# RMS-norm broadcast rebuilt as a masked copy plus one ones-matmul, with the context norm's roots, the wdkv weight split and the VectorE issue order rearranged to suit

A Trainium2 kernel in Tile, reviewed for correctness before it was run.

## The reference

~~~python
import math
import jax
import jax.numpy as jnp
from jax import lax
import numpy as np
D_MODEL = 1024
BATCH = 1
SEQ = 512
DEPTH = 2
GRID_W = 64
CTX_LEN = 256
N_MIXERS = 2
N_MLA = (DEPTH + 1) // 2
N_HYENA = DEPTH // 2
MLA_HEADS = 16
QK_NOPE = 64
QK_ROPE = 32
QK_DIM = QK_NOPE + QK_ROPE
V_HEAD = 64
Q_LORA = 512
KV_LORA = 256
ROPE_THETA = 10000.0
Q_BLOCK = 128
HY_BANDS = 16
HY_POS_DIM = 1 + 2 * HY_BANDS
HY_FILTER_HIDDEN = 64
HY_DECAY_SLOW = math.log(100.0) / 1.5
HY_DECAY_FAST = math.log(100.0) / 0.3
HY_FILTER_INIT = 0.02
D_FF = 2816
EPS = 1e-6
F32 = jnp.float32
kernel_name = 'hybrid_mla_hyena_prefix_dit'
def rmsnorm(x, g):
    xf = x.astype(F32)
    y = xf * lax.rsqrt(jnp.mean(xf * xf, axis=-1, keepdims=True) + EPS)
    return (y * g.astype(F32)).astype(x.dtype)
def modulate(h, shift, scale):
    return h * (1 + scale) + shift
def dwconv3(x, w, b):
    xp = jnp.pad(x, ((0, 0), (1, 1), (0, 0)))
    return xp[:, :-2] * w[0] + xp[:, 1:-1] * w[1] + xp[:, 2:] * w[2] + b
def axial_rope_tables(rows):
    row = jnp.repeat(jnp.arange(rows, dtype=F32), GRID_W)
    col = jnp.tile(jnp.arange(GRID_W, dtype=F32), rows)
    half = QK_ROPE // 2
    inv_freq = ROPE_THETA ** (-jnp.arange(0, half, 2, dtype=F32) / half)
    ang_r = row[:, None] * inv_freq
    ang_c = col[:, None] * inv_freq
    ang = jnp.concatenate([ang_r, ang_r, ang_c, ang_c], axis=-1)
    return jnp.cos(ang), jnp.sin(ang)
def apply_axial_rope(x, cos, sin):
    q = QK_ROPE // 4
    xf = x.astype(F32)
    rot = jnp.concatenate([-xf[..., q:2 * q], xf[..., :q], -xf[..., 3 * q:], xf[..., 2 * q:3 * q]], axis=-1)
    return (xf * cos + rot * sin).astype(x.dtype)
def mla_queries(h, w_dq, g_q, w_uq, cos, sin):
    B, L, _ = h.shape
    cq = rmsnorm(h @ w_dq, g_q)
    q = (cq @ w_uq).reshape(B, L, MLA_HEADS, QK_DIM)
    q_nope, q_pe = q[..., :QK_NOPE], q[..., QK_NOPE:]
    if cos is not None:
        q_pe = apply_axial_rope(q_pe, cos[None, :, None, :], sin[None, :, None, :])
    return jnp.concatenate([q_nope, q_pe], axis=-1)
def mla_keys_values(h, w_dkv, g_kv, w_uk, w_uv, cos, sin):
    B, L, _ = h.shape
    kv = h @ w_dkv
    ckv = rmsnorm(kv[..., :KV_LORA], g_kv)
    k_pe = kv[..., KV_LORA:]
    if cos is not None:
        k_pe = apply_axial_rope(k_pe, cos[None], sin[None])
    k_nope = (ckv @ w_uk).reshape(B, L, MLA_HEADS, QK_NOPE)
    v = (ckv @ w_uv).reshape(B, L, MLA_HEADS, V_HEAD)
    k_pe = jnp.broadcast_to(k_pe[:, :, None, :], (B, L, MLA_HEADS, QK_ROPE))
    return jnp.concatenate([k_nope, k_pe], axis=-1), v
def block_attention(q, k, v):
    B, Lq, H, dk = q.shape
    nblk = Lq // Q_BLOCK
    scale = 1.0 / math.sqrt(dk)
    qb = q.reshape(B, nblk, Q_BLOCK, H, dk).transpose(1, 0, 2, 3, 4)
    def one_block(qblk):
        s = jnp.einsum('bqhd,bkhd->bhqk', qblk, k).astype(F32) * scale
        p = jax.nn.softmax(s, axis=-1).astype(v.dtype)
        return jnp.einsum('bhqk,bkhd->bqhd', p, v)
    o = lax.map(one_block, qb)
    return o.transpose(1, 0, 2, 3, 4).reshape(B, Lq, H * v.shape[-1])
def hyena_pos_features(L):
    t = jnp.linspace(0.0, 1.0, L, dtype=F32)
    w = 2.0 * math.pi * jnp.arange(L, dtype=F32) / L
    f = jnp.linspace(1e-4, HY_BANDS - 1, HY_BANDS, dtype=F32)
    z = jnp.concatenate([t[:, None], jnp.cos(w[:, None] * f), -jnp.sin(w[:, None] * f)], axis=-1)
    return t, z
def hyena_filters(L, f_w1, f_b1, f_freq1, f_w2, f_b2, f_freq2, f_w3, decay):
    t, z = hyena_pos_features(L)
    h = jnp.sin(f_freq1.astype(F32) * (z @ f_w1.astype(F32) + f_b1.astype(F32)))
    h = jnp.sin(f_freq2.astype(F32) * (h @ f_w2.astype(F32) + f_b2.astype(F32)))
    h = h @ f_w3.astype(F32)
    window = jnp.exp(-t[:, None] * jnp.abs(decay.astype(F32))[None, :])
    d = h.shape[1] // 2
    return h[:, :d] * window, h[:, d:] * window
def two_sided_fftconv(u, h_fwd, h_bwd):
    L = u.shape[1]
    filt = jnp.concatenate([h_fwd, jnp.zeros((1, h_fwd.shape[1]), F32), h_bwd[1:][::-1]], axis=0)
    filt_f = jnp.fft.rfft(filt, n=2 * L, axis=0)
    u_f = jnp.fft.rfft(u.astype(F32), n=2 * L, axis=1)
    y = jnp.fft.irfft(u_f * filt_f[None], n=2 * L, axis=1)[:, :L]
    return y.astype(u.dtype)
def hyena_mixer(u, w_in, b_in, conv_w, conv_b, f_w1, f_b1, f_freq1, f_w2, f_b2, f_freq2, f_w3, decay, d_bias, w_out, b_out):
    L = u.shape[1]
    z = dwconv3(u @ w_in + b_in, conv_w, conv_b)
    x1, x2, v = jnp.split(z, 3, axis=-1)
    h_fwd, h_bwd = hyena_filters(L, f_w1, f_b1, f_freq1, f_w2, f_b2, f_freq2, f_w3, decay)
    v = v * x2
    y = (two_sided_fftconv(v, h_fwd, h_bwd) + v * d_bias) * x1
    return y @ w_out + b_out
def conv_ffn(h, w_up, conv_w, conv_b, w_down):
    z = dwconv3(h @ w_up, conv_w, conv_b)
    a, g = jnp.split(z, 2, axis=-1)
    return (jax.nn.silu(g) * a) @ w_down
def setup_inputs(seed: int = 0) -> dict:
    key = jax.random.key(seed)
    ks = jax.random.split(key, 40)
    D = D_MODEL
    def nrm(i, shape, scale):
        return jax.random.normal(ks[i], shape, F32) * scale
    def gain(i, shape):
        return 1.0 + nrm(i, shape, 0.05)
    decay_base = jnp.linspace(HY_DECAY_SLOW, HY_DECAY_FAST, D, dtype=F32)
    return {
        'x': nrm(0, (BATCH, SEQ, D), 1.0),
        'c': nrm(1, (BATCH, D), 1.0),
        'ctx': nrm(2, (BATCH, CTX_LEN, D), 1.0),
        'c_ctx': nrm(3, (D,), 1.0),
        'mod_w': nrm(4, (DEPTH, D, 6 * D), D ** -0.5),
        'mod_b': nrm(5, (DEPTH, 6 * D), 0.02),
        'norm_mix_g': gain(6, (DEPTH, D)),
        'norm_ffn_g': gain(7, (DEPTH, D)),
        'mla_w_dq': nrm(8, (N_MLA, D, Q_LORA), D ** -0.5),
        'mla_g_q': gain(9, (N_MLA, Q_LORA)),
        'mla_w_uq': nrm(10, (N_MLA, Q_LORA, MLA_HEADS * QK_DIM), Q_LORA ** -0.5),
        'mla_w_dkv': nrm(11, (N_MLA, D, KV_LORA + QK_ROPE), D ** -0.5),
        'mla_g_kv': gain(12, (N_MLA, KV_LORA)),
        'mla_w_uk': nrm(13, (N_MLA, KV_LORA, MLA_HEADS * QK_NOPE), KV_LORA ** -0.5),
        'mla_w_uv': nrm(14, (N_MLA, KV_LORA, MLA_HEADS * V_HEAD), KV_LORA ** -0.5),
        'mla_w_o': nrm(15, (N_MLA, MLA_HEADS * V_HEAD, D), (MLA_HEADS * V_HEAD) ** -0.5),
        'hy_w_in': nrm(16, (N_HYENA, D, 3 * D), D ** -0.5),
        'hy_b_in': nrm(17, (N_HYENA, 3 * D), 0.02),
        'hy_conv_w': nrm(18, (N_HYENA, 3, 3 * D), 3 ** -0.5),
        'hy_conv_b': nrm(19, (N_HYENA, 3 * D), 0.02),
        'hy_f_w1': nrm(20, (N_HYENA, HY_POS_DIM, HY_FILTER_HIDDEN), HY_POS_DIM ** -0.5),
        'hy_f_b1': nrm(21, (N_HYENA, HY_FILTER_HIDDEN), 0.1),
        'hy_f_freq1': gain(22, (N_HYENA, HY_FILTER_HIDDEN)),
        'hy_f_w2': nrm(23, (N_HYENA, HY_FILTER_HIDDEN, HY_FILTER_HIDDEN), HY_FILTER_HIDDEN ** -0.5),
        'hy_f_b2': nrm(24, (N_HYENA, HY_FILTER_HIDDEN), 0.1),
        'hy_f_freq2': gain(25, (N_HYENA, HY_FILTER_HIDDEN)),
        'hy_f_w3': nrm(26, (N_HYENA, HY_FILTER_HIDDEN, 2 * D), HY_FILTER_INIT),
        'hy_decay': decay_base[None, :] * (1.0 + nrm(27, (N_HYENA, D), 0.05)),
        'hy_d_bias': nrm(28, (N_HYENA, D), 1.0),
        'hy_w_out': nrm(29, (N_HYENA, D, D), D ** -0.5),
        'hy_b_out': nrm(30, (N_HYENA, D), 0.02),
        'ffn_w_up': nrm(31, (DEPTH, D, 2 * D_FF), D ** -0.5),
        'ffn_conv_w': nrm(32, (DEPTH, 3, 2 * D_FF), 3 ** -0.5),
        'ffn_conv_b': nrm(33, (DEPTH, 2 * D_FF), 0.02),
        'ffn_w_down': nrm(34, (DEPTH, D_FF, D), D_FF ** -0.5),
        'final_g': gain(35, (D,)),
    }
def reference(x, c, ctx, c_ctx, mod_w, mod_b, norm_mix_g, norm_ffn_g,
              mla_w_dq, mla_g_q, mla_w_uq, mla_w_dkv, mla_g_kv, mla_w_uk, mla_w_uv, mla_w_o,
              hy_w_in, hy_b_in, hy_conv_w, hy_conv_b, hy_f_w1, hy_f_b1, hy_f_freq1, hy_f_w2, hy_f_b2,
              hy_f_freq2, hy_f_w3, hy_decay, hy_d_bias, hy_w_out, hy_b_out,
              ffn_w_up, ffn_conv_w, ffn_conv_b, ffn_w_down, final_g):
    L = x.shape[1]
    ROWS = L // GRID_W
    cos, sin = axial_rope_tables(ROWS)
    silu_c = jax.nn.silu(c)
    silu_cc = jax.nn.silu(c_ctx)
    h_ctx = ctx
    for i in range(DEPTH):
        last = i == DEPTH - 1
        j = i // N_MIXERS
        mod_x = silu_c @ mod_w[i] + mod_b[i]
        mod_c = silu_cc @ mod_w[i] + mod_b[i]
        sh1, sc1, g1, sh2, sc2, g2 = [m[:, None, :] for m in jnp.split(mod_x, 6, axis=-1)]
        csh1, csc1, cg1, csh2, csc2, cg2 = jnp.split(mod_c, 6, axis=-1)
        hx = modulate(rmsnorm(x, norm_mix_g[i]), sh1, sc1)
        if i % N_MIXERS == 0:
            hc = modulate(rmsnorm(h_ctx, norm_mix_g[i]), csh1, csc1)
            qx = mla_queries(hx, mla_w_dq[j], mla_g_q[j], mla_w_uq[j], cos, sin)
            kx, vx = mla_keys_values(hx, mla_w_dkv[j], mla_g_kv[j], mla_w_uk[j], mla_w_uv[j], cos, sin)
            kc, vc = mla_keys_values(hc, mla_w_dkv[j], mla_g_kv[j], mla_w_uk[j], mla_w_uv[j], None, None)
            ox = block_attention(qx, jnp.concatenate([kc, kx], axis=1), jnp.concatenate([vc, vx], axis=1))
            x = x + g1 * (ox @ mla_w_o[j])
            if not last:
                qc = mla_queries(hc, mla_w_dq[j], mla_g_q[j], mla_w_uq[j], None, None)
                oc = block_attention(qc, kc, vc)
                h_ctx = h_ctx + cg1 * (oc @ mla_w_o[j])
        else:
            hy = (hy_w_in[j], hy_b_in[j], hy_conv_w[j], hy_conv_b[j], hy_f_w1[j], hy_f_b1[j], hy_f_freq1[j],
                  hy_f_w2[j], hy_f_b2[j], hy_f_freq2[j], hy_f_w3[j], hy_decay[j], hy_d_bias[j],
                  hy_w_out[j], hy_b_out[j])
            x = x + g1 * hyena_mixer(hx, *hy)
            if not last:
                hc = modulate(rmsnorm(h_ctx, norm_mix_g[i]), csh1, csc1)
                h_ctx = h_ctx + cg1 * hyena_mixer(hc, *hy)
        ffn = (ffn_w_up[i], ffn_conv_w[i], ffn_conv_b[i], ffn_w_down[i])
        x = x + g2 * conv_ffn(modulate(rmsnorm(x, norm_ffn_g[i]), sh2, sc2), *ffn)
        if not last:
            h_ctx = h_ctx + cg2 * conv_ffn(modulate(rmsnorm(h_ctx, norm_ffn_g[i]), csh2, csc2), *ffn)
    return rmsnorm(x, final_g)
_drawn_inputs = setup_inputs
def setup_inputs(seed=0):
    import zlib
    import numpy as np
    out = dict(_drawn_inputs(seed))
    spreads = {}
    factors = {'mla_g_q': 8.0,
     'mla_g_kv': 2.673,
     'hy_b_out': 8.0,
     'ffn_conv_b': 2.853,
     'hy_b_in': 2.741,
     'hy_f_freq2': 2.695}
    for name, (base, spread) in spreads.items():
        noise = np.random.default_rng([zlib.crc32(name.encode()), seed]).standard_normal(out[name].shape)
        drawn = base * np.exp(spread * noise) if base else spread * noise
        out[name] = jnp.asarray(drawn.astype(out[name].dtype))
    for name, factor in factors.items():
        out[name] = (out[name] * factor).astype(out[name].dtype)
    return out
~~~

## The kernel before

This version passed the check below.

Parts that the change does not touch are left out, as marked.

~~~python
import math
from contextlib import ExitStack
import concourse.bass as bass
import concourse.tile as tile
from concourse import mybir
from concourse._compat import with_exitstack
F32 = mybir.dt.float32
F32R = mybir.dt.float32r
I32 = mybir.dt.int32
AF = mybir.ActivationFunctionType
ALU = mybir.AluOpType
AX = mybir.AxisListType
PSUM = bass.MemoryType.PSUM
DRAM = bass.MemoryType.DRAM
P = 128
D = 1024
NC = D // P
T = 512
TC = 256
TK = T + TC
HEADS = 16
DFF = 2816
NE = 2
HK = 6
NFF = DFF // P
NFH = NFF // 2
EPS = 1e-6
ATT_SCALE = 1.0 / math.sqrt(96.0)
VEC = [
# ... lines 30 to 37 left out
VOFF = {}
# ... lines 39 to 42 left out
NV = _o
CST = [("ident", 128), ("tneg", 4), ("sgn", 1), ("perm", 128)]
COFF = {}
# ... lines 46 to 49 left out
NCST = _o
NCP = COFF["perm"][0]
@with_exitstack
def hybrid_kernel(ctx, tc, A, out):
# ... lines 54 to 59 left out
    lane = {"after": None, "since": None}
    def mm(*args, **kw):
        i = nc.tensor.matmul(*args, **kw)
        in_order(lane["after"], i)
# ... lines 64 to 73 left out
    gp = ctx.enter_context(tc.tile_pool(name="gp", bufs=1, side="right"))
    wp = ctx.enter_context(tc.tile_pool(name="wp", bufs=2, side="right"))
    hp = ctx.enter_context(tc.tile_pool(name="hp", bufs=1, side="left"))
    dr = ctx.enter_context(tc.tile_pool(name="dr", bufs=1, space=DRAM))
    psum = [None, 0, 0]
    def in_order(prev, cur):
        if prev is not None:
            info = mybir.DependencyInfo(mybir.DependencyClass.NoSync, mybir.DependencyReason.DATA)
            tc.add_manual_dep(cur.ins, prev.ins.name, info, reason="issue order")
        return cur
    def pst(name):
        return psum[0].tile([P, 512], F32, tag="ps", name=name, bufs=psum[1])
    def pso(name):
        return psum[0].tile([P, 512], F32, tag="o", name=name, bufs=psum[2])
    def psum_pool(stack, name, n, o=2):
        psum[:] = [stack.enter_context(tc.tile_pool(name=name, bufs=1, space=PSUM, reuse_waits="tile")), n, o]
    vec = gp.tile([P, NV], F32, name="vec")
    cst = gp.tile([P, NCP], F32, name="cst")
    fw = wp.tile([P, 2048], F32, tag="wr", name="fw", bufs=3)
# ... lines 93 to 105 left out
    ident_r = gp.tile([P, P], F32R, name="ident_r")
    perm_r = gp.tile([P, P], F32R, name="perm_r")
    nc.gpsimd.tensor_copy(out=ident_r, in_=ident)
    ones = gp.tile([P, 64], F32, name="ones")
    nc.gpsimd.memset(ones, 1.0)
    pick = {}
    def make_pick(pool):
        t = pick[0] = pool.tile([P, 4, P], F32, name="pick")
        nc.gpsimd.memset(t, 0.0)
        for g in range(4):
            nc.gpsimd.memset(t[32 * g:32 * g + 1, g, :], 1.0)
    modc = gp.tile([P, 2, 48, 2], F32, name="modc")
    gsc = gp.tile([P, 5, 8], F32, name="gsc")
    hcc = gp.tile([P, 3, 24], F32, name="hcc")
    sc = gp.tile([P, 8], F32, name="sc")
    fspec = dr.tile([4, 2, P, 2, 2, 256], F32, name="fspec")
    xspill = dr.tile([P, NC, T], F32, name="xspill")
    hpar = {}
    hi_of = lambda t, out: nc.scalar.copy(out=out, in_=t)
    def split_w(src, n):
        wr = wp.tile([P, 2048], F32, tag="wr", name="wr", bufs=3)
        dma(out=wr[:, :n], in_=src)
        wh = wp.tile([P, 2048], F32R, tag="wh", name="wh", bufs=2)
        wl = wp.tile([P, 2048], F32R, tag="wl", name="wl", bufs=2)
        for a in range(0, n, 1024):
            c = slice(a, min(a + 1024, n))
            nc.scalar.copy(out=wh[:, c], in_=wr[:, c])
            vtt(out=wl[:, c], in0=wr[:, c], in1=wh[:, c], op=ALU.subtract)
        return wh, wl
    def wcols(w, kc, cols):
        return w[:, :kc * cols].rearrange("p (k m) -> p k m", m=cols)
    def mm3(ps, ah, al, bh, bl, first, last):
        mm(ps, lhsT=ah, rhs=bh, start=first, stop=False)
        mm(ps, lhsT=ah, rhs=bl, start=False, stop=False)
        return mm(ps, lhsT=al, rhs=bh, start=False, stop=last)
    def gemm(jobs, rh, rl, nk, parts=(slice(None),), halfway=None):
        for i, c in enumerate(parts):
            for group in (jobs,) if i == 0 else (jobs[:2], jobs[2:]):
                for k in range(nk):
                    for ps, wh, wl, c0 in group:
                        m = mm3(ps[:, c], wh[:, k, c0:c0 + P], wl[:, k, c0:c0 + P], rh(k)[:, c], rl(k)[:, c],
                                k == 0, k == nk - 1)
                    if halfway and k == nk // 2 - 1:
                        halfway(m)
    class Mods:
# ... lines 151 to 154 left out
        def load(self, k0, pool, tag, bufs):
            l, u, n, k = k0
            w = pool.tile([P, 2048], F32, tag=tag, name="mw", bufs=bufs)[:, :n * 1024]
            dma(out=w, in_=A["modw"][l, k * P:(k + 1) * P, u * 1024:(u + n) * 1024])
            return w
        def rows(self, lhsT, w, n, first, last):
            if first:
                self.p = psum[0].tile([P, 512], F32, tag="m", name="modp", bufs=1)
            c = n * 256
            for g in range(4):
                m = mm(self.p[32 * g:32 * g + 32, :c], lhsT=lhsT, rhs=w[:, g * c:(g + 1) * c], start=first, stop=last)
                in_order(self.gate, m)
            return m
        def columns(self, l, u, n, ns, pool):
            nj = 2 * n
            ev = pool.tile([P, 512], F32, tag="sq", name="ev", bufs=2)[:, :nj * P]
# ... lines 171 to 178 left out
            vtt(out=mo, in0=qv, in1=mb.broadcast_to([P, 4, nj, ns]), op=ALU.add)
        def step_pe(self, n, ws, pool, ahead=0):
            m = None
            for _ in range(min(n, len(self.todo))):
# ... lines 183 to 189 left out
        def flush(self):
            self.finish()
            if self.due:
# ... lines 193 to 195 left out
                self.ready = group
        def finish(self):
            if self.ready:
                l, u, n, pool = self.ready
                self.ready = None
                self.columns(l, u, n, 1, pool)
        def step(self, n, pool, bufs, after):
# ... lines 203 to 206 left out
            for _ in range(min(n, len(self.todo))):
# ... lines 208 to 210 left out
                if k == 0:
                    self.acc = pool.tile([P, 2048], F32, tag="macc", name="macc", bufs=2)[:, :n * 1024]
# ... lines 213 to 224 left out
    class Norm:
        def __init__(self, n, nt, dim, tmp, halves=1):
            self.n, self.nt, self.dim, self.tmp = n, nt, dim, tmp
            self.nh, self.nth = halves, nt // halves
# ... lines 229 to 232 left out
        def square(self, name):
            return self.tmp.tile([P, min(self.nt, 4) * P], F32, tag="sq", name=name, bufs=2)
        def flush(self, lag=0):
            while self.due and self.due[0][0] <= self.n_add - lag:
                self.colsum(*self.due.pop(0)[1:])
        def colsum(self, src, h, first, last):
            w = self.nth * 32
            for g in range(4):
# ... lines 241 to 244 left out
        def add(self, xj, h=None):
# ... lines 246 to 253 left out
            if j == 0 and n > 2:
                self.acc = self.tmp.tile([P, self.nt * P], F32, tag="sqa", name="sqa", bufs=1)
                act(out=self.acc, in_=xj, func=AF.Square)
                return
            if self.nt > 4:
                w = self.nt * 64
                sqs = [self.square("sq")[:, :w] for _ in range(2)]
                for i, t in enumerate(sqs):
                    c = slice(i * w, i * w + w)
                    vtt(out=t, in0=xj[:, c], in1=xj[:, c], op=ALU.mult)
                self.due.append((self.n_add, sqs, 0, j == 0, j == n - 1))
                return
            sq = self.square("sq")[:, :w * len(hs)]
            if j < n - 1 and n > 2:
                act(out=sq, in_=xj, func=AF.Square)
                acc = self.acc[:, hs[0] * w:hs[-1] * w + w]
                nc.gpsimd.tensor_tensor(out=acc, in0=acc, in1=sq, op=ALU.add)
                if j == n - 2:
                    for i in hs:
                        self.due.append((self.n_add, self.acc[:, i * w:(i + 1) * w], i, True, False))
                return
            vtt(out=sq, in0=xj, in1=xj, op=ALU.mult)
            for i, q in enumerate(hs):
                self.due.append((self.n_add, sq[:, i * w:(i + 1) * w], q, j == 0, j == n - 1))
        def roots(self, h=0, after=None, mm_after=None):
            if mm_after is not None:
                self.last = [mm_after] * self.nh
            self.flush()
            w = self.nth * 32
            v = self.square("rsq")
            vv, y = v[:, :w], v[:, w:2 * w]
            t_ = v[:, 2 * w:3 * w] if w <= P else self.square("rsq2")[:, :w]
            in_order(after, vts(out=vv, in0=self.cols[h][:, :w], scalar1=1.0 / self.dim, scalar2=EPS, op0=ALU.mult,
                                op1=ALU.add))
            vts(out=y.bitcast(I32), in0=vv.bitcast(I32), scalar1=-0.5, scalar2=float(0x5F3759DF), op0=ALU.mult,
                op1=ALU.add)
            for _ in range(3):
                stt(out=t_, in0=y, scalar=-0.5, in1=y, op0=ALU.mult, op1=ALU.mult)
                vtt(out=t_, in0=t_, in1=vv, op=ALU.mult)
                stt(out=y, in0=t_, scalar=1.5, in1=y, op0=ALU.add, op1=ALU.mult)
            return y
        def finish(self, bc, h=0, after=None, mm_after=None, y=None):
            if y is None:
                y = self.roots(h, after, mm_after)
            w = self.nth * 32
            n = 4 // len(bc)
            for g in range(4):
                b = bc[g // n][:, (g % n) * w:(g % n + 1) * w]
                in_order(mm_after, mm(b, lhsT=pick[0][:, g, :], rhs=y, start=True, stop=True))
    def rstd_bc(chunks, nt, dim, tmp, bc, after=None):
        nm = Norm(len(chunks), nt, dim, tmp)
        for xj in chunks:
            nm.add(xj)
        nm.finish(bc, 0, after)
    def modulated(xj, gs, bc, sh, hi, lo, tmp, n):
        t = tmp.tile([P, n], F32, tag="hx", name="hx", bufs=2)
        stt(out=t, in0=xj, scalar=gs, in1=bc, op0=ALU.mult, op1=ALU.mult)
        act(out=hi, in_=t, func=AF.Identity, bias=sh, scale=1.0)
        return stt(out=lo, in0=t, scalar=sh, in1=hi, op0=ALU.add, op1=ALU.subtract)
    def scaled(xj, g, bc, hi, lo, tmp, n):
        t = tmp.tile([P, n], F32, tag="hx", name="hx", bufs=2)
        stt(out=t, in0=xj, scalar=g, in1=bc, op0=ALU.mult, op1=ALU.mult)
        nc.scalar.copy(out=hi, in_=t)
        vtt(out=lo, in0=t, in1=hi, op=ALU.subtract)
    def conv3(p, z, w0, w1, w2, b):
        act(out=z, in_=p, func=AF.Identity, bias=b, scale=w1)
        stt(out=z[:, 1:T], in0=p[:, 0:T - 1], scalar=w0, in1=z[:, 1:T], op0=ALU.mult, op1=ALU.add)
        stt(out=z[:, 0:T - 1], in0=p[:, 1:T], scalar=w2, in1=z[:, 0:T - 1], op0=ALU.mult, op1=ALU.add)
    def new_h(name):
        hh = hp.tile([P, NC, T], F32R, tag="hh", name=name + "h")
        hl = hp.tile([P, NC, T], F32R, tag="hl", name=name + "l")
        return hh, hl
    TH = (slice(0, T // 2), slice(T // 2, T))
    class ToH:
        def __init__(self, x, nm, slot, l, shw, tmp, name):
            self.x, self.nm, self.tmp, self.name = x, nm, tmp, name
            self.slot, self.l, self.shw = slot, l, shw
            self.cuts = TH if nm.nh == 2 else (slice(0, T),)
            self.n = T // nm.nh
            self.bc = []
        def prep(self, mm_after=None, y=None):
            i = len(self.bc)
            self.bc.append(pso("bc")[:, :self.n])
            self.nm.finish([self.bc[i]], i, None, mm_after, y)
        def run(self):
            while len(self.bc) < len(self.cuts):
                self.prep()
            hh, hl = new_h(self.name)
# ... lines 342 to 346 left out
    def sin_of(ps, b, f, pool, outs, n):
        a = pool.tile([P, T], F32, tag="ff", name="sa", bufs=2)[:, :n]
        r = pool.tile([P, T], F32, tag="ff", name="sn", bufs=2)[:, :n]
# ... lines 350 to 360 left out
    def load_dft(pool, src, shape, tag, bufs, name, sub=vtt):
        raw = pool.tile([P] + shape, F32, tag=tag, name="dftraw", bufs=bufs)
        dma(out=raw, in_=src)
        hi = pool.tile([P] + shape, F32R, name=name + "h")
        lo = pool.tile([P] + shape, F32R, name=name + "l")
# ... lines 366 to 368 left out
    def filter_phase(early, between, mods):
        with tc.tile_pool(name="fp", bufs=1, side="left", reuse_waits="tile") as fp:
            w3 = wp.tile([P, D], F32, tag="wr", name="w3", bufs=3)
            w3h = fp.tile([P, D], F32R, name="w3h")
            w3l = fp.tile([P, D], F32R, name="w3l")
            db = fp.tile([P, D], F32, name="db")
            dec = fp.tile([P, D], F32, name="dec")
# ... lines 376 to 378 left out
            H = T // 2
# ... lines 380 to 382 left out
            h1 = fp.tile([P, H], F32, tag="win", name="h1", bufs=2)
            sin_of(p1, V("fb1"), V("ff1"), fp, [(h1, slice(None))], H)
            h2 = fp.tile([P, T], F32, tag="fee", name="h2", bufs=1)
            hs = [[fp.tile([P, T], F32R, name=f"hs{a}{b}") for b in range(2)] for a in range(2)]
# ... lines 387 to 403 left out
            ME = load_dft(fp, A["dft"][:, 0:4], [4, P], "fs", 3, "dfte", nc.gpsimd.tensor_tensor)
            MO = [load_dft(fp, A["odft"][ci], [2, 2, P], "fs", 3, f"dfto{ci}", nc.gpsimd.tensor_tensor) for ci in range(2)]
# ... lines 406 to 408 left out
            for hf in range(2):
# ... lines 410 to 412 left out
                for t in range(4):
                    win = fp.tile([P, 512], F32, tag="win", name="win", bufs=2)
                    act(out=win, in_=dec[:, cs], func=AF.Exp, scale=K("tneg")[:, t:t + 1])
                    for a in range(2):
# ... lines 417 to 419 left out
                        f = fp.tile([P, 512], F32, tag="ff", name="ff", bufs=2)
# ... lines 421 to 425 left out
                for ci in range(2):
# ... lines 427 to 430 left out
                    e = fp.tile([P, 512], F32, tag="fee", name="fee", bufs=1)
# ... lines 432 to 435 left out
                    ev = [fp.tile([P, 512], F32, tag=f"fev{kt}", name="fev", bufs=1) for kt in range(2)]
# ... lines 437 to 440 left out
                    for kt in range(2):
# ... lines 442 to 445 left out
                        fs = fp.tile([P, 2, 512], F32, tag="fs", name="fs", bufs=3)
# ... lines 447 to 452 left out
    vst = [dr.tile([4, P, 6, P], F32, name=f"vst{i}") for i in range(2)]
    rst = [[dr.tile([2, T], F32, name=f"rst{a}{p}") for p in range(HEADS // 2)] for a in range(2)]
    def mla():
        L = {}
        with ExitStack() as st:
            a1 = st.enter_context(tc.tile_pool(name="a1", bufs=1, side="left"))
            x = a1.tile([P, NC, T], F32, tag="x", name="x")
            xc = a1.tile([P, NC, TC], F32, tag="xc", name="xc")
            s2 = pick[1] = a1.tile([P, 8, 32], F32, name="s2")
            nc.gpsimd.memset(s2, 0.0)
            act(out=s2[:, :, 0], in_=V("c"), func=AF.Silu)
            act(out=s2[:, :, 1], in_=V("cctx"), func=AF.Silu)
            nc.gpsimd.tensor_copy(out=sc, in_=s2[:, :, 0])
            make_pick(a1)
            psum_pool(st, "pa", 5)
            mods = Mods([(0, 0, 2), (0, 2, 2)])
            slots = [(wp, "wh", 2), (wp, "wh", 2), (wp, "wl", 2), (wp, "wl", 2), (a1, "mw", 2), (a1, "mw", 2),
                     (wp, "wr", 3), (wp, "wr", 3)]
            ws = []
            def early():
                ws.extend(mods.load(mods.todo[k], *slots[k]) for k in range(NE))
            def ahead():
                ws.extend(mods.load(mods.todo[k], a1, "mw", 2) for k in range(2))
            def first_loads():
                ws.extend(mods.load(mods.todo[k], *slots[k]) for k in range(NE, 4))
                for i in range(4):
                    dma(out=x[:, 2 * i:2 * i + 2, :], in_=A["x"][:, 2 * i:2 * i + 2, :])
                ws.extend(mods.load(mods.todo[k], *slots[k]) for k in range(4, 8))
                dma(out=xc, in_=A["ctx"])
            nm = Norm(NC, 4, D, a1)
            nm_ctx = []
            hooks, started, wk = [], [], []
            L["wdkv"] = wk
            def between():
                if not started:
                    started.append(True)
                    first_loads()
                    step = lambda: mods.step_pe(1, ws, a1)
                    add = lambda j: (lambda: nm.add(x[:, j, :]))
                    def add_ctx(j0):
                        if not j0:
                            nm_ctx.append(Norm(NC, 2, D, a1))
                        for j in range(j0, j0 + 4):
                            nm_ctx[0].add(xc[:, j, :])
                    hooks.extend([()] * 2 + [(step, add(0), add(1))] + [(step, add(j)) for j in range(2, 8)] + [(step, ahead)])
                    hooks.append((lambda: L.update(yx=nm.roots(0, None, lane["last"])),))
                    hooks.extend((lambda j=j: add_ctx(j),) for j in (0, 4))
                    hooks.extend([(), (), (lambda: L.update(yc=nm_ctx[0].roots(0, None, lane["last"])),)])
                    hooks[HK] += (lambda: wk.append(split_w(A["wdkv0"], 2048)),)
                    hooks[7] += (lambda: wk.append(split_w(A["wdkv1"], 1024)),)
                elif hooks:
                    for f in hooks.pop(0):
                        f()
            filter_phase(early, between, mods)
            while hooks:
                between()
            at = atx.enter_context(tc.tile_pool(name="at", bufs=1, side="right", reuse_waits="tile"))
            L["at"] = at
            L["cos"] = at.tile([P, T], F32, name="cosq")
            L["sin"] = at.tile([P, T], F32, name="sinq")
            L["ckh"] = at.tile([P, 2, TK], F32R, name="ckh")
            L["ckl"] = at.tile([P, 2, TK], F32R, name="ckl")
            L["kb"] = [(at.tile([P, TK], F32R, name=f"kh{i}"), at.tile([P, TK], F32R, name=f"kl{i}")) for i in range(2)]
            dma(out=L["cos"], in_=A["rope"][0])
            dma(out=L["sin"], in_=A["rope"][1])
            with tc.tile_pool(name="a2", bufs=1, side="left", reuse_waits="tile") as a2:
                latents(lambda n: mods.step_pe(n, ws, a1, 2), nm, nm_ctx[0], a1, a1, a2, x, xc, L)
        with ExitStack() as st:
            ab = st.enter_context(tc.tile_pool(name="ab", bufs=1, side="left", reuse_waits="tile"))
            psum_pool(st, "pb", 7, 1)
            return attention(ab, L)
    def latents(step, nm, nm_ctx, nrm, a1, a2, x, xc, L):
        at, cosq, sinq, ckh, ckl = (L[n] for n in ("at", "cos", "sin", "ckh", "ckl"))
        make_gs(0, 0, 1, "gmix0", 0)
        make_gs(1, 0, 1, "gmix0", 1)
        to_x = ToH(x, nm, 0, 0, 0, a2, "hx")
        to_x.prep(None, L["yx"])
        step(2)
        hh, hl = to_x.run()
        bcc = pso("bcc")
        ch, cl = (a2.tile([P, NC, TC], F32R, tag=n, name=n) for n in ("ch", "cl"))
        def context(m):
            nm_ctx.finish([bcc[:, :TC]], 0, None, m, L["yc"])
            for j in range(NC):
                modulated(xc[:, j, :], gsc[:, 1, j:j + 1], bcc[:, :TC], mcol(0, 0, j, 1), ch[:, j, :], cl[:, j, :], a2, TC)
        both = a1.tile([P, NC, T], F32, tag="x", name="cq")
        cq, kpe = both[:, 0:4, :], both[:, 4:6, :].rearrange("p a b -> p (a b)")[:, :TK]
        wk = [(wcols(w[0], 8, c), wcols(w[1], 8, c)) for w, c in zip(L["wdkv"], (256, 128))]
        for rh, rl, n, o in ((hh, hl, T, TC), (ch, cl, TC, 0)):
            pss = [pst(f"kv{i}") for i in range(3)]
            gemm([(pss[0][:, :n], *wk[0], 0), (pss[1][:, :n], *wk[0], P), (pss[2][:, :n], *wk[1], 0)],
                 lambda k: rh[:, k, :], lambda k: rl[:, k, :], 8, halfway=context if o else None)
            if o:
                ckv = a1.tile([P, 2, TK], F32, tag="xc", name="ckv")
            nc.scalar.copy(out=ckv[:, 0, o:o + n], in_=pss[0][:, :n])
            nc.scalar.copy(out=ckv[:, 1, o:o + n], in_=pss[1][:, :n])
            if o:
                t1 = a2.tile([P, T], F32, tag="hx", name="kt1", bufs=2)
                vtt(out=t1[64:96], in0=pss[2][64:96, :], in1=cosq[64:96], op=ALU.mult)
                vtt(out=kpe[64:96, TC:], in0=pss[2][96:128, :], in1=sinq[96:128], op=ALU.mult)
                vtt(out=kpe[64:96, TC:], in0=kpe[64:96, TC:], in1=t1[64:96], op=ALU.add)
            else:
                nc.scalar.copy(out=kpe[64:96, :TC], in_=pss[2][64:96, :n])
            step(2)
        kb = L["kb"]
        nk = Norm(2, 6, 256, nrm)
        def norm_kv(m):
            bk = [pst(f"bk{i}")[:, :384] for i in range(2)]
            nk.finish(bk, 0, None, m)
            for j in range(2):
                for i in range(2):
                    c = slice(384 * i, 384 * i + 384)
                    scaled(ckv[:, j, c], V("gkv", j, j + 1), bk[i], ckh[:, j, c], ckl[:, j, c], a2, 384)
        for b in range(2):
            w = split_w(A["wdq"][b], 2048)
            w = (wcols(w[0], 8, 256), wcols(w[1], 8, 256))
            pss = [pst(f"dq{i}") for i in range(2)]
            gemm([(pss[0], *w, 0), (pss[1], *w, P)], lambda k: hh[:, k, :], lambda k: hl[:, k, :], 8,
                 halfway=norm_kv if b else None)
            for i in range(2):
# ... lines 573 to 579 left out
        wr = wp.tile([P, 2048], F32, tag="wr", name="wr", bufs=3)
        dma(out=wr, in_=A["wuv"])
        wr = wcols(wr, 2, 1024)
        u0 = [wcols(a2.tile([P, 2048], F32R, tag=t, name="wuv"), 2, 512) for t in ("ch", "cl")]
        u1 = [[at.tile([P, T], F32R, tag="wv", name="wuv", bufs=4) for k in range(2)] for _ in range(2)]
# ... lines 585 to 590 left out
        def prod_v(hf, t):
# ... lines 592 to 595 left out
            sb = at.tile([P, T], F32, tag="vsb", name="vsb", bufs=2)
            nc.scalar.copy(out=sb, in_=pv)
            dma(out=vst[hf][:, :, t, :].rearrange("q p d -> p q d"), in_=sb.rearrange("p (q d) -> p q d", q=4))
        perm = a2.tile([P, T], F32, tag="hx", name="perm", bufs=2)[:, :P]
        dma(out=perm, in_=A["cst"][:, NCP:])
        nc.gpsimd.tensor_copy(out=perm_r, in_=perm)
        L["prod_v"] = prod_v
        L["wuq"] = split_w(A["wuq"][0], 1536)
        bq = pso("bq")
        L["cqh"], L["cql"] = (wp.tile([P, 4, T], F32R, tag="wr", name=n, bufs=3) for n in ("cqh", "cql"))
# ... lines 606 to 609 left out
        nc.scalar.copy(out=kh[64:96], in_=kpe[64:96])
        nc.gpsimd.tensor_tensor(out=kl[64:96], in0=kpe[64:96], in1=kh[64:96], op=ALU.subtract)
        nc.gpsimd.tensor_copy(out=kh[96:97], in_=ones[96:97, 0:1].broadcast_to([1, TK]))
        same_rope(kb, 1)
        for t in range(6):
            if t < 2:
                prod_k(0, t, kb, L)
            if t == 3:
                nq.finish([bq])
            prod_v(0, t)
        prod_v(1, 0)
# ... lines 621 to 624 left out
            dma(out=kb[i][a][64:n].bitcast(F32), in_=kb[0][a][64:n].bitcast(F32))
    def split_ps(src, hi, lo, sub=vtt):
        nc.scalar.copy(out=hi, in_=src)
        sub(out=lo, in0=src, in1=hi, op=ALU.subtract)
    def prod_k(p, i, kb, L):
        ckh, ckl = L["ckh"], L["ckl"]
        wh, wl = (wcols(w, 2, 1024) for w in L["wuk"])
        cs, ks = slice(p * P, p * P + P), slice(i * 384, i * 384 + 384)
        pk = pst("pk")[:, :384]
        for k in range(2):
            mm3(pk, wh[:, k, cs], wl[:, k, cs], ckh[:, k, ks], ckl[:, k, ks], k == 0, k == 1)
        for b in range(2):
            kh, kl = kb[(2 * p + b) % 4]
            split_ps(pk[64 * b:64 * b + 64], kh[0:64, ks], kl[0:64, ks])
    def attention(ab, L):
        at, cosq, sinq, cqh, cql = (L[n] for n in ("at", "cos", "sin", "cqh", "cql"))
        kb = L["kb"] + [(ab.tile([P, TK], F32R, name=f"kh{i}"), ab.tile([P, TK], F32R, name=f"kl{i}")) for i in (2, 3)]
        qb = [(ab.tile([P, T], F32R, name=f"qh{i}"), ab.tile([P, T], F32R, name=f"ql{i}")) for i in range(4)]
        wq = {0: tuple(wcols(w, 4, 384) for w in L["wuq"])}
        def load_wq(g):
            wr = wp.tile([P, 2048], F32, tag="wr", name="wr", bufs=3)
            dma(out=wr[:, :1536], in_=A["wuq"][g])
            wh = wp.tile([P, 2048], F32R, tag="wh", name="wh", bufs=2)
            wl = wp.tile([P, 2048], F32R, tag="wl", name="wl", bufs=2)
            wq[g] = (wcols(wh, 4, 384), wcols(wl, 4, 384))
            def part(i):
                c = slice(512 * i, 512 * i + 512)
                nc.scalar.copy(out=wh[:, c], in_=wr[:, c])
                vtt(out=wl[:, c], in0=wr[:, c], in1=wh[:, c], op=ALU.subtract)
            return part
        for i in (2, 3):
# ... lines 656 to 658 left out
        def load_v(p):
            vf[p] = ab.tile([P, 6, 2, 64], F32, tag="vf", name="vf", bufs=2)
            dma(out=vf[p].rearrange("p k b d -> p k (b d)"), in_=vst[p // 4][p % 4])
        def gemm_q(g, r):
            pe = pst("pq")
            gemm([(pe, *wq[g], r * P)], lambda k: cqh[:, k, :], lambda k: cql[:, k, :], 4)
            return pe
        rope = {}
        def rope_in(g):
            pe = gemm_q(g, 0)
            ph = ab.tile([P, T], F32R, tag="ph", name="rph", bufs=1)
            pl = ab.tile([P, T], F32R, tag="pl", name="rpl", bufs=1)
            split_ps(pe, ph, pl)
            sb = ab.tile([P, T], F32, tag="ou", name="rsb", bufs=2)
            vtt(out=sb, in0=pe, in1=cosq, op=ALU.mult)
            return ph, pl, sb
        def rope_out(g, ph, pl, sb):
            rot = pst("rot")
            mm(rot, lhsT=perm_r, rhs=ph, start=True, stop=False)
            mm(rot, lhsT=perm_r, rhs=pl, start=False, stop=True)
            qt = ab.tile([P, T], F32, tag="rb", name="rqt", bufs=1)
            vtt(out=qt, in0=rot, in1=sinq, op=ALU.mult)
            vtt(out=sb, in0=sb, in1=qt, op=ALU.add)
            if g == 0:
                for b in range(2):
                    nc.scalar.copy(out=qb[b][0][64:96], in_=sb[32 * b:32 * b + 32])
            rope[g] = [at.tile([P, T], F32R, tag="rope", name="rope", bufs=2) for _ in range(2)]
            split_ps(sb, *rope[g], vtt if g else nc.gpsimd.tensor_tensor)
            if g == 0:
                for b in range(2):
# ... lines 689 to 695 left out
        def prod_q(p):
            pe = gemm_q(p // 2, 1 + p % 2)
            for b in range(2):
                qh, ql = qb[(2 * p + b) % 4]
                split_ps(pe[64 * b:64 * b + 64], qh[0:64], ql[0:64])
        mxs, m2s = {}, {}
        def max_step(h, qt):
            kh, _ = kb[h % 4]
            qh, _ = qb[h % 4]
            if qt == 0:
                m2s[h] = ab.tile([P, 4, 2], F32, tag="m2", name="m2", bufs=2)
            for i in range(2):
                sm = pst("sm")[:, :384]
                mm(sm, lhsT=qh[0:96, qt * P:(qt + 1) * P], rhs=kh[0:96, i * 384:(i + 1) * 384], start=True, stop=True)
                nc.vector.reduce_max(out=m2s[h][:, qt, i:i + 1], in_=sm, axis=AX.X)
            if qt == 3:
                mxs[h] = ab.tile([P, 4], F32R, tag="mx", name="mx", bufs=2)
                vtt(out=mxs[h], in0=m2s[h][:, :, 0], in1=m2s[h][:, :, 1], op=ALU.max)
        def max_row(h):
            mr = pst("mr")
            for qt in range(4):
                mm(mr[0:1, qt * P:(qt + 1) * P], lhsT=mxs[h][:, qt:qt + 1], rhs=ident_r, start=True, stop=True)
            act(out=qb[h % 4][0][96:97], in_=mr[0:1, :], func=AF.Copy, scale=-1.0)
        pts, accs = {}, {}
        def s_step(h, kt):
# ... lines 721 to 723 left out
            s = pst("s")
            mm(s, lhsT=kh[0:97, ks], rhs=qh[0:97], start=True, stop=False)
            mm(s, lhsT=kh[0:96, ks], rhs=ql[0:96], start=False, stop=False)
            mm(s, lhsT=kl[0:96, ks], rhs=qh[0:96], start=False, stop=True)
            pf = ab.tile([P, T], F32, tag="pf", name="pf", bufs=11)
            act(out=pf, in_=s, func=AF.Exp, scale=ATT_SCALE)
# ... lines 730 to 732 left out
            if kt == 1:
                accs[h] = at.tile([P, T], F32, tag="wv", name="acc", bufs=4)
                prev = pts[h, 0]
            else:
                prev = accs[h]
            add = vtt if h >= HEADS - 2 and kt > 3 else nc.gpsimd.tensor_tensor
            add(out=accs[h], in0=prev, in1=pf, op=ALU.add)
        pos = {}
        ous, norm = {}, []
        def value_block(p, kts, sums=None):
            since, lane["since"] = lane["since"], []
            if sums is not None:
                rsum = pst("rsum")
                for b in range(2):
                    mm(rsum[64 * b:64 * b + 64], lhsT=ones[:, 0:64], rhs=accs.pop(2 * sums + b), start=True, stop=True)
            if kts and kts[0] == 0:
                pos[p] = pso("po")
# ... lines 750 to 759 left out
            if kts and kts[-1] == 5:
                ous[p] = ab.tile([P, T], F32, tag="ou", name="ou", bufs=2)
                nc.scalar.copy(out=ous[p], in_=pos.pop(p))
            if sums is not None:
                p = sums
                sm = ab.tile([P, T], F32, tag="sm", name="sm", bufs=1)
# ... lines 766 to 772 left out
                rb = ab.tile([P, T], F32, tag="rb", name="rb", bufs=1)
# ... lines 774 to 782 left out
        NP = HEADS // 2
# ... lines 784 to 790 left out
        for h in range(2):
            m2 = ab.tile([P, 4, 2], F32, tag="m2", name="m2", bufs=2)
            mxs[h] = ab.tile([P, 4], F32R, tag="mx", name="mx", bufs=2)
            for qt in range(4):
                for i in range(2):
                    b1 = pst("b1")[:, :384]
                    mm(b1, lhsT=qb[h][0][0:96, qt * P:(qt + 1) * P], rhs=kb[h][0][0:96, i * 384:(i + 1) * 384],
                       start=True, stop=True)
                    nc.vector.reduce_max(out=m2[:, qt, i:i + 1], in_=b1, axis=AX.X)
                if qt == 2:
                    L["prod_v"](1, 3 + h)
            prod_k(1, h, kb, L)
# ... lines 803 to 809 left out
        def mod_load(n):
            hf, k = divmod(n, NC)
            w = mod[n] = at.tile([P, T], F32, tag="vsb", name="mw", bufs=2)
            dma(out=w, in_=A["modw"][0, k * P:(k + 1) * P, 4096 + hf * 512:4608 + hf * 512])
        def mod_step():
# ... lines 815 to 819 left out
            w = mod.pop(n)
            if k == 0:
                acc = mod["acc"] = ab.tile([P, T], F32, tag="macc", name="macc", bufs=1)
                vts(out=acc, in0=w, scalar1=sc[:, k:k + 1], scalar2=None, op0=ALU.mult)
            else:
                acc = mod["acc"]
                stt(out=acc, in0=w, scalar=sc[:, k:k + 1], in1=acc, op0=ALU.mult, op1=ALU.add)
            if n + 2 < 2 * NC:
                mod_load(n + 2)
        def mod_rows(hf):
            mp = pst("modp")[:, :P]
            for g in range(4):
                mm(mp[32 * g:32 * g + 32], lhsT=ones[:, 0:32], rhs=mod["acc"][:, g * P:(g + 1) * P], start=True, stop=True)
            mod["ev"] = mod["acc"][:, :P]
            nc.scalar.copy(out=mod["ev"], in_=mp)
        def mod_cols(hf):
# ... lines 836 to 840 left out
        def side(n, i):
# ... lines 842 to 855 left out
            elif i == 2:
                if n > 1:
                    prod_q(n)
                if n % 2 and n // 2 + 1 < 4:
                    parts.append(load_wq(n // 2 + 1))
            elif 2 < i < 11:
                max_step(2 * n + (i - 3) // 4, (i - 3) % 4)
# ... lines 863 to 921 left out
    def ffn(x, l, hh, hl, fp, nm, mid, extra):
# ... lines 923 to 925 left out
        def post(jj, pss):
            zs = []
            for i, p in enumerate(pss):
                z = fp.tile([P, T], F32, tag=f"z{i}", name=f"z{i}", bufs=2)
# ... lines 930 to 932 left out
            sg = fp.tile([P, T], F32, tag="sg", name="sg", bufs=2)
            act(out=sg, in_=zs[1], func=AF.Silu)
            vtt(out=sg, in0=sg, in1=zs[0], op=ALU.mult)
            gh = fp.tile([P, T], F32R, tag="gh", name="gh", bufs=NFH)
            gl = fp.tile([P, T], F32R, tag="gl", name="gl", bufs=NFH)
# ... lines 938 to 971 left out
    def hyena(hh, hl):
        with tc.tile_pool(name="hy", bufs=1, side="left", reuse_waits="tile") as hy:
            yf = hy.tile([P, NC, T], F32, name="yf")
            M = {}
# ... lines 976 to 982 left out
            def zconv(p, c, tag, bufs):
                z = hy.tile([P, T], F32, tag=tag, name=tag, bufs=bufs)
# ... lines 985 to 988 left out
            def quarter(qi):
                fq = hy.tile([P, 2, 2, 2, 256], F32, tag="fq", name="fq", bufs=1)
                for kt in range(2):
                    dma(out=fq[:, kt], in_=fspec[qi, kt])
                uh = hy.tile([P, 4, 256], F32R, tag="uh", name="uh")
                ul = hy.tile([P, 4, 256], F32R, tag="ul", name="ul")
# ... lines 995 to 1007 left out
                def conv(b):
# ... lines 1009 to 1014 left out
                    us[b] = hy.tile([P, 4, P], F32, tag="u", name="u", bufs=1)
# ... lines 1016 to 1043 left out
                IM = (M["ce"], M["se"]), (M["co"], M["so"])
                zz = {}
                for nm in ("eh", "el", "oh", "ol"):
                    zz[nm] = hy.tile([P, 2, 2, 256], F32R, tag="zz" + nm, name="zz" + nm)
                two = lambda t: t.rearrange("p (a b) -> p a b", a=2)
                eo = []
                for o in range(2):
# ... lines 1051 to 1055 left out
                    e = hy.tile([P, 2, 256], F32, tag="se", name="se", bufs=1)
                    nc.scalar.copy(out=e, in_=pa)
                    s0 = hy.tile([P, 2, 256], F32, tag=f"eo0{o}", name="eo0", bufs=1)
                    s1 = hy.tile([P, 2, 256], F32, tag=f"eo1{o}", name="eo1", bufs=1)
# ... lines 1060 to 1067 left out
                for kt in range(2):
                    zs = []
                    for si, op in enumerate((ALU.add, ALU.subtract)):
                        s = eo[1][kt] if si else hy.tile([P, 2, 256], F32, tag="s0", name="s0", bufs=1)
                        vtt(out=s, in0=eo[0][kt], in1=eo[1][kt], op=op)
                        f = fq[:, kt, si]
                        m1 = hy.tile([P, 2, 256], F32, tag="m1", name="m1", bufs=1)
                        vtt(out=m1, in0=s, in1=f, op=ALU.mult)
                        z = hy.tile([P, 2, 256], F32, tag=f"zs{si}", name=f"zs{si}", bufs=1)
                        vtt(out=z[:, 0], in0=m1[:, 0], in1=m1[:, 1], op=ALU.subtract)
                        m2 = hy.tile([P, 2, 256], F32, tag="m2", name="m2", bufs=1)
# ... lines 1079 to 1082 left out
                    for nm, op in (("e", ALU.add), ("o", ALU.subtract)):
                        s = hy.tile([P, 2, 256], F32, tag="s0", name="se", bufs=1) if nm == "e" else zs[1]
# ... lines 1085 to 1123 left out
    with tc.tile_pool(name="f0", bufs=1, side="left", reuse_waits="tile") as fp:
        x = fp.tile([P, NC, T], F32, name="x0")
# ... lines 1126 to 1142 left out
    with tc.tile_pool(name="f1", bufs=1, side="left", reuse_waits="tile") as fp:
        x = fp.tile([P, NC, T], F32, name="x1")
# ... lines 1145 to 1150 left out
        th = ToH(x, Norm(NC, 4, D, fp, 2), None, None, None, fp, None)
        def finish(m=None):
            th.prep(m)
            c = TH[len(th.bc) - 1]
# ... lines 1155 to 1160 left out
def _consts():
# ... lines 1162 to 1185 left out
    col = np.tile(np.arange(64, dtype=f32), T // 64)
# ... lines 1187 to 1189 left out
    rope = np.stack([np.tile(np.cos(ang).T, (4, 1)), np.tile((np.sin(ang) * sg).T, (4, 1))]).astype(f32)
# ... lines 1191 to 1199 left out
def _pack(i):
# ... lines 1201 to 1251 left out
    r["fw2"] = np.tile(i["hy_f_w2"][0], (2, 2))
# ... lines 1253 to 1257 left out
def kernel(**inputs):
# ... lines 1259 to 1265 left out
    A = {
        name[3:]: nc.dram_tensor(name, a.shape, mybir.dt.from_np(a.dtype), kind="ExternalInput").ap()
        for name, a in arrays.items()
    }
    out = nc.dram_tensor("out_x", (P, NC, T), F32, kind="ExternalOutput").ap()
# ... lines 1271 to 1276 left out
~~~

## The change

The per-token reciprocal root was spread to all partitions by four fp32 matmuls, each with its own pick matrix. The new code lays the roots out block-diagonally with one VectorE multiply against a [P, 4] mask, then sums the partitions with a single ones-matmul, so TensorE issues one wide product per output and the pick table shrinks. The context norm's roots move next to their use inside the key/value product, which stops them holding a scratch buffer early. The wdkv residuals move to GpSimd, and the modulation accumulations are queued behind attention's critical VectorE work.

~~~diff
--- before.py
+++ after.py
@@ -109,29 +109,32 @@
     ones = gp.tile([P, 64], F32, name="ones")
     nc.gpsimd.memset(ones, 1.0)
     pick = {}
     def make_pick(pool):
-        t = pick[0] = pool.tile([P, 4, P], F32, name="pick")
-        nc.gpsimd.memset(t, 0.0)
+        t = pool.tile([P, P], F32, name="full")
+        nc.gpsimd.memset(t, 1.0)
+        q = pool.tile([P, 4], F32, name="pick")
+        nc.gpsimd.memset(q, 0.0)
         for g in range(4):
-            nc.gpsimd.memset(t[32 * g:32 * g + 1, g, :], 1.0)
+            nc.gpsimd.memset(q[32 * g:32 * g + 1, g:g + 1], 1.0)
+        pick[0] = t, q
     modc = gp.tile([P, 2, 48, 2], F32, name="modc")
     gsc = gp.tile([P, 5, 8], F32, name="gsc")
     hcc = gp.tile([P, 3, 24], F32, name="hcc")
     sc = gp.tile([P, 8], F32, name="sc")
     fspec = dr.tile([4, 2, P, 2, 2, 256], F32, name="fspec")
     xspill = dr.tile([P, NC, T], F32, name="xspill")
     hpar = {}
     hi_of = lambda t, out: nc.scalar.copy(out=out, in_=t)
-    def split_w(src, n):
+    def split_w(src, n, sub=vtt):
         wr = wp.tile([P, 2048], F32, tag="wr", name="wr", bufs=3)
         dma(out=wr[:, :n], in_=src)
         wh = wp.tile([P, 2048], F32R, tag="wh", name="wh", bufs=2)
         wl = wp.tile([P, 2048], F32R, tag="wl", name="wl", bufs=2)
         for a in range(0, n, 1024):
             c = slice(a, min(a + 1024, n))
             nc.scalar.copy(out=wh[:, c], in_=wr[:, c])
-            vtt(out=wl[:, c], in0=wr[:, c], in1=wh[:, c], op=ALU.subtract)
+            sub(out=wl[:, c], in0=wr[:, c], in1=wh[:, c], op=ALU.subtract)
         return wh, wl
     def wcols(w, kc, cols):
         return w[:, :kc * cols].rearrange("p (k m) -> p k m", m=cols)
     def mm3(ps, ah, al, bh, bl, first, last):
@@ -296,11 +299,18 @@
             if y is None:
                 y = self.roots(h, after, mm_after)
             w = self.nth * 32
             n = 4 // len(bc)
-            for g in range(4):
-                b = bc[g // n][:, (g % n) * w:(g % n + 1) * w]
-                in_order(mm_after, mm(b, lhsT=pick[0][:, g, :], rhs=y, start=True, stop=True))
+            full, one = pick[0]
+            for i, b in enumerate(bc):
+                if i:
+                    d = self.tmp.tile([P, T], F32, tag="sqa", name="sqd", bufs=1)[:, :n * w]
+                else:
+                    d = self.square("sqd")[:, :n * w]
+                shape = [P, n, w]
+                vtt(out=d.rearrange("p (g t) -> p g t", g=n), in0=y.rearrange("p (g t) -> p g t", g=1).broadcast_to(shape),
+                    in1=one[:, i * n:(i + 1) * n].rearrange("p (g t) -> p g t", t=1).broadcast_to(shape), op=ALU.mult)
+                in_order(mm_after, mm(b, lhsT=full, rhs=d, start=True, stop=True))
     def rstd_bc(chunks, nt, dim, tmp, bc, after=None):
         nm = Norm(len(chunks), nt, dim, tmp)
         for xj in chunks:
             nm.add(xj)
@@ -496,11 +506,10 @@
                             nm_ctx[0].add(xc[:, j, :])
                     hooks.extend([()] * 2 + [(step, add(0), add(1))] + [(step, add(j)) for j in range(2, 8)] + [(step, ahead)])
                     hooks.append((lambda: L.update(yx=nm.roots(0, None, lane["last"])),))
                     hooks.extend((lambda j=j: add_ctx(j),) for j in (0, 4))
-                    hooks.extend([(), (), (lambda: L.update(yc=nm_ctx[0].roots(0, None, lane["last"])),)])
-                    hooks[HK] += (lambda: wk.append(split_w(A["wdkv0"], 2048)),)
-                    hooks[7] += (lambda: wk.append(split_w(A["wdkv1"], 1024)),)
+                    hooks[HK] += (lambda: wk.append(split_w(A["wdkv0"], 2048, nc.gpsimd.tensor_tensor)),)
+                    hooks[7] += (lambda: wk.append(split_w(A["wdkv1"], 1024, nc.gpsimd.tensor_tensor)),)
                 elif hooks:
                     for f in hooks.pop(0):
                         f()
             filter_phase(early, between, mods)
@@ -531,9 +540,9 @@
         hh, hl = to_x.run()
         bcc = pso("bcc")
         ch, cl = (a2.tile([P, NC, TC], F32R, tag=n, name=n) for n in ("ch", "cl"))
         def context(m):
-            nm_ctx.finish([bcc[:, :TC]], 0, None, m, L["yc"])
+            nm_ctx.finish([bcc[:, :TC]], 0, to_x.end, m)
             for j in range(NC):
                 modulated(xc[:, j, :], gsc[:, 1, j:j + 1], bcc[:, :TC], mcol(0, 0, j, 1), ch[:, j, :], cl[:, j, :], a2, TC)
         both = a1.tile([P, NC, T], F32, tag="x", name="cq")
         cq, kpe = both[:, 0:4, :], both[:, 4:6, :].rearrange("p a b -> p (a b)")[:, :TK]
@@ -624,9 +633,9 @@
         for a, n in ((0, 97), (1, 96)):
             dma(out=kb[i][a][64:n].bitcast(F32), in_=kb[0][a][64:n].bitcast(F32))
     def split_ps(src, hi, lo, sub=vtt):
         nc.scalar.copy(out=hi, in_=src)
-        sub(out=lo, in0=src, in1=hi, op=ALU.subtract)
+        lane["dve"] = sub(out=lo, in0=src, in1=hi, op=ALU.subtract)
     def prod_k(p, i, kb, L):
         ckh, ckl = L["ckh"], L["ckl"]
         wh, wl = (wcols(w, 2, 1024) for w in L["wuk"])
         cs, ks = slice(p * P, p * P + P), slice(i * 384, i * 384 + 384)
@@ -706,9 +715,9 @@
                 m2s[h] = ab.tile([P, 4, 2], F32, tag="m2", name="m2", bufs=2)
             for i in range(2):
                 sm = pst("sm")[:, :384]
                 mm(sm, lhsT=qh[0:96, qt * P:(qt + 1) * P], rhs=kh[0:96, i * 384:(i + 1) * 384], start=True, stop=True)
-                nc.vector.reduce_max(out=m2s[h][:, qt, i:i + 1], in_=sm, axis=AX.X)
+                lane["dve"] = nc.vector.reduce_max(out=m2s[h][:, qt, i:i + 1], in_=sm, axis=AX.X)
             if qt == 3:
                 mxs[h] = ab.tile([P, 4], F32R, tag="mx", name="mx", bufs=2)
                 vtt(out=mxs[h], in0=m2s[h][:, :, 0], in1=m2s[h][:, :, 1], op=ALU.max)
         def max_row(h):
@@ -819,12 +828,13 @@
             hf, k = divmod(n, NC)
             w = mod.pop(n)
             if k == 0:
                 acc = mod["acc"] = ab.tile([P, T], F32, tag="macc", name="macc", bufs=1)
-                vts(out=acc, in0=w, scalar1=sc[:, k:k + 1], scalar2=None, op0=ALU.mult)
+                i = vts(out=acc, in0=w, scalar1=sc[:, k:k + 1], scalar2=None, op0=ALU.mult)
             else:
                 acc = mod["acc"]
-                stt(out=acc, in0=w, scalar=sc[:, k:k + 1], in1=acc, op0=ALU.mult, op1=ALU.add)
+                i = stt(out=acc, in0=w, scalar=sc[:, k:k + 1], in1=acc, op0=ALU.mult, op1=ALU.add)
+            in_order(lane["dve"], i)
             if n + 2 < 2 * NC:
                 mod_load(n + 2)
         def mod_rows(hf):
             mp = pst("modp")[:, :P]
~~~

## The check

The check is the build for the chip, then a run in the instruction-level simulator with its race detector on. The run must end, and the outputs must be finite and agree with the reference within bounds. The ways it can end:

A. it passes
B. a data race: two accesses to the same memory (SBUF, PSUM or DRAM) that nothing orders, a PSUM bank conflict among them
C. a semaphore race: a wait that different increments can meet, or an increment or clear that is not ordered with a wait and can change what the wait sees
D. deadlock or hang: instructions wait on each other for ever, whether the build finds the cycle, the simulator stops, or the run times out
E. NaN or inf turns up in an output or on the way
F. wrong values: finite, but they differ from the reference by more than the check allows
G. a read of memory that was never written or still holds another tile's data, or an access out of bounds
H. the build refuses the kernel: no space, an operand or instruction that the hardware rules do not allow, or a check of the builder such as low-precision accumulation
I. the chip stops the program with an error

## The review, before the run

**Algebra of the new broadcast.** `colsum` writes each 32-partition group g with the sums of token block g, so all 128 rows of `y` are written and finite. `d[k,g,t] = y[k,t]*q[k,g]` keeps only row 32g. The ones-matmul then returns `y[32g,t]` in column (g,t), as the four pick matmuls did. Multiplying by 0 and 1 adds no error. Safe.

**Shapes.**
- nt=4: w=128, n=4, 512 columns.
- Context: w=64, 256 columns, which fits its [P, 256] square.
- `nk`: w=192, n=2, 384 columns per output, matching `bk`.
- Two halves: 256 columns.
- Each product stays within one bank of 512 fp32. Safe.

**`nk` scratch.** `rsq` and `rsq2` take both "sq" slots. `rsq2` is released after the last Newton step, so `sqd` can follow. The second output uses "sqa", whose context accumulator is finished by then. Safe.

**GpSimd split.** SBUF operands only, and the same F32/F32R mix as `load_dft`. Safe.

**`lane["dve"]`.** It is set by `prod_k` before any `mod_step`, and it only adds edges to earlier instructions. Safe.

**`to_x.end`.** Its assignment is not shown. `modulated` returns its last instruction, which fits such a field. Small risk.

**Other users of `pick[0]`.** It is now a tuple. An unseen indexer would fail at build. Small risk.

**Slots of tag "sq" in `a1` (least trusted).** `nm` and `nm_ctx` share pool `a1`, and `square` gives `tag="sq"`, `bufs=2`. Traced in code order:

1. Hook 10, `nm.roots`, puts `yx` in an `rsq` tile, slot A. It is kept until `to_x.prep(None, L["yx"])` reads it.
2. Hooks 11 and 12 run `nm_ctx[0].add` for j=0..7. Squares 1 to 6 pass through slot B, each freed by its GpSimd add.
3. For j=7 the code reaches `vtt(out=sq, ...)` and `self.due.append(...)`. The colsum reading that square is only queued. No visible `add` path flushes after this append, so slot B stays held until `nm_ctx.roots` calls `self.flush()`.
4. Before the change, the last hook called `nm_ctx.roots`. That flushed square 7 and put `yc` in slot B. Finishing x then needed no new "sq" tile, because the pick matmuls read `yx` directly.
5. Now that hook is gone, and `to_x.prep` calls `nm.finish`, which asks for `d = self.square("sqd")`, a third live tile. Slot A cannot be freed, because the multiply that writes `d` is what reads `yx`. Slot B waits for the context's colsum.
6. That colsum is emitted in `context(m)`, through `nm_ctx.finish([bcc[:, :TC]], 0, to_x.end, m)`. There `self.last = [mm_after] * self.nh` is evidently what `colsum` orders its matmuls behind, so they follow `m`.
7. `m` is a matmul halfway through the x key/value `gemm`. It reads `hh`, made by `to_x.run()` from `bc`, which is the ones-matmul of `d`.

The ring is: `d` needs slot B, slot B needs the context colsum, the colsum needs `m`, `m` needs `hh`, `hh` needs `bc`, and `bc` needs `d`. Two slots face three live tiles. Moving the context roots removes `yc` as a holder, but leaves the unflushed square in its place. Nothing visible flushes `nm_ctx` between hook 12 and `context`. The scheduler should find this at build.

An escape would be a hidden flush of `nm_ctx`. The `mm_after` argument exists to tie the colsum to `m`.

**PSUM.** In pool "pa" there are five "ps", two "o" and one "m" banks. The context's column sums are made later now. Beside three kv banks, or `bc` ahead of `bcc`, the counts still fit.

**Races and numerics.** Tile orders every access touched here, and the values do not change.

Chances: A 0.14, B 0.01, C 0.01, D 0.76, E 0.01, F 0.01, G 0.01, H 0.05, I 0.00.

Forecast: D

## The result

The version deadlocked.

~~~text
DeadlockException: Deadlock detected!
Tile sqd_663 (needed by I-664, InstTensorTensor from kernel.py::310) is waiting for a slot of tag 'sq' of pool 'a1' (bufs=2); all of that tag's slots are held by rsq_514, sq_579.
Tile wh_959 (needed by I-961, InstTensorCopy from kernel.py::135) is waiting for a slot of tag 'wh' (without tag= or offset=, a tile's tag is its name) of pool 'wp' (bufs=2); all of that tag's slots are held by wh_385, wh_424.
Tile wr_1154 (needed by I-1155, InstDMACopy from kernel.py::590) is waiting for a slot of tag 'wr' (without tag= or offset=, a tile's tag is its name) of pool 'wp' (bufs=3); all of that tag's slots are held by wr_1049, wr_1146, wr_957.
If the tiles on a line above must be live at the same time, raise bufs= for their tag or give some of them another tag.
  line 1281, in kernel: with tile.TileContext(nc) as tc:
~~~

## The repair

A later version passed the same check. Against the failing version:

~~~diff
--- before.py
+++ after.py
@@ -500,18 +500,22 @@
                     step = lambda: mods.step_pe(1, ws, a1)
                     add = lambda j: (lambda: nm.add(x[:, j, :]))
                     def add_ctx(j0):
                         if not j0:
                             nm_ctx.append(Norm(NC, 2, D, a1))
                         for j in range(j0, j0 + 4):
                             nm_ctx[0].add(xc[:, j, :])
                     hooks.extend([()] * 2 + [(step, add(0), add(1))] + [(step, add(j)) for j in range(2, 8)] + [(step, ahead)])
                     hooks.append((lambda: L.update(yx=nm.roots(0, None, lane["last"])),))
+                    def spread():
+                        L["bcx"] = pso("bc")
+                        nm.finish([L["bcx"]], 0, None, lane["last"], L["yx"])
+                    hooks.append((spread,))
                     hooks.extend((lambda j=j: add_ctx(j),) for j in (0, 4))
                     hooks[HK] += (lambda: wk.append(split_w(A["wdkv0"], 2048, nc.gpsimd.tensor_tensor)),)
                     hooks[7] += (lambda: wk.append(split_w(A["wdkv1"], 1024, nc.gpsimd.tensor_tensor)),)
                 elif hooks:
                     for f in hooks.pop(0):
                         f()
             filter_phase(early, between, mods)
             while hooks:
                 between()
@@ -529,19 +533,19 @@
         with ExitStack() as st:
             ab = st.enter_context(tc.tile_pool(name="ab", bufs=1, side="left", reuse_waits="tile"))
             psum_pool(st, "pb", 7, 1)
             return attention(ab, L)
     def latents(step, nm, nm_ctx, nrm, a1, a2, x, xc, L):
         at, cosq, sinq, ckh, ckl = (L[n] for n in ("at", "cos", "sin", "ckh", "ckl"))
         make_gs(0, 0, 1, "gmix0", 0)
         make_gs(1, 0, 1, "gmix0", 1)
         to_x = ToH(x, nm, 0, 0, 0, a2, "hx")
-        to_x.prep(None, L["yx"])
+        to_x.bc.append(L["bcx"])
         step(2)
         hh, hl = to_x.run()
         bcc = pso("bcc")
         ch, cl = (a2.tile([P, NC, TC], F32R, tag=n, name=n) for n in ("ch", "cl"))
         def context(m):
             nm_ctx.finish([bcc[:, :TC]], 0, to_x.end, m)
             for j in range(NC):
                 modulated(xc[:, j, :], gsc[:, 1, j:j + 1], bcc[:, :TC], mcol(0, 0, j, 1), ch[:, j, :], cl[:, j, :], a2, TC)
         both = a1.tile([P, NC, T], F32, tag="x", name="cq")
~~~

## Which parts matter

Each of these was run through the same check:

- only the part of the repair at lines 509 to 509 (from `hooks.extend((lambda j=j: add_ctx(j),) for j in (0, 4))`) of the failing version: deadlocked, as before

## Why

**Where the message points.** Line 310 is the new multiply in `Norm.finish`, `vtt(out=d.rearrange("p (g t) -> p g t", g=n), ...`. Its output is `d = self.square("sqd")[:, :n * w]`, and `square` draws from `tag="sq"` with `bufs=2`. The norms of x and of the context share pool `a1`.

**Code order, holders first.**
- `rsq_514` is the x roots, made in the hook `L.update(yx=nm.roots(...))`. Its last reader is `finish`, called by `to_x.prep(None, L["yx"])`.
- `sq_579` comes later, from the context adds. For j from 1 to 6, `act` fills the square and the GpSimd add reads it at once, so each is released; j=0 writes the accumulator directly. For j=7 the code fills the square and then only does `self.due.append(...)`, and the reading colsum waits for a flush.
- `sqd_663` comes next, when `to_x.prep` runs `finish`.
- The context's flush is in `roots`, reached from `nm_ctx.finish([bcc[:, :TC]], 0, to_x.end, m)`. That runs at `halfway` of the x key/value gemm, after `to_x.run()`.

**The ring.** `rsq_514` cannot be released, because the multiply that writes `sqd_663` is its reader. `sq_579` needs the context colsum, which is emitted after matmul `m`. That matmul reads `hh`, `hh` needs `bc`, and `bc` is the ones-matmul of `sqd_663`. Three tiles must be live in two slots.

**Which edits combine.** Previously `finish`, given `y`, made no "sq" tile, and the `yc` hook flushed the j=7 square before `latents`. The change added a third "sq" tile and also removed that flush. Restoring the `yc` hook alone would likely not help, since `yc` would then occupy the second slot (not run).

**The other two lines are consequences.** `wh_959` is at line 135, the copy in `split_w`. Its holders `wh_385` and `wh_424` are the two wdkv splits, which the stalled key/value gemm must read. `wr_1154` is the `wuv` load at line 590, later still. One of its holders, `wr_957`, evidently waits for its split into `wh_959`.

**The repair.** The hook `spread` calls `nm.finish` right after the x roots and before any context square. `sqd` then takes the second slot, its multiply releases `rsq`, and the ones-matmul releases `sqd`. The result waits in PSUM as `L["bcx"]`. `to_x.bc.append(L["bcx"])` replaces the `prep` call, so the x broadcast no longer requests an "sq" tile while the j=7 square is pending. Later, the context colsum frees that square before the context's own roots and `sqd` need two slots.

The run of the insertion before line 509 alone still deadlocked. The old `prep` call was still there, asking for a second `sqd` after the context squares and keeping `yx` live. Both halves are therefore needed. The replacement alone would find no `L["bcx"]` (not run). Together they cure the ring, because the three tiles no longer have to be live at once.

The GpSimd split and the `lane["dve"]` edges stayed unchanged in the later version that passed, so they are not the cause.

**Not settled.** The body of `colsum` is left out, so the exact edge that keeps it behind `m` is not shown; `self.last = [mm_after] * self.nh` suggests it. The partial run's message is not printed.

## On a chip

The build stops on the ring, so nothing reaches a chip. The ring is real rather than an over-strict check: with two slots and `sq_579` written before `sqd_663`, as in the code order here, no order that holds the context colsum behind `m` keeps all three tiles intact, so engines obeying the same slot waits would never proceed. This rests on the code and the tool message.

## The review in hindsight

The review was right, and named both holders and the waiter that the tool printed. The deciding step was following one queued reader: "The colsum reading that square is only queued." It then asked who flushes it, and found only `nm_ctx.roots`, now inside `context(m)`. Step 5 added the other half: "Slot A cannot be freed, because the multiply that writes `d` is what reads `yx`."

It also compared with the passing version and saw that removing `yc` as a holder only left the unflushed square in its place.

The link from colsum to `m` was inferred ("evidently"), since that body is left out. The review said so. It did not carry the ring on to the "wh" and "wr" tags, which the message lists as further waiters; these are consequences and change nothing.

## What to carry to other kernels

When a helper gains a scratch tile, list for every call what already holds that tag's slots at that point in code order, including tiles whose only reader is still queued in a list. An input that the new instruction itself reads counts as held. Moving a call later also moves any flush hidden inside it, so check which tiles that flush used to release. Of several waits in a deadlock message, start with the earliest waiter in code order and see whether the others merely follow from it.
